# A change to a kernel

A Trainium2 kernel in raw Bass. Each change is traced through the code before it is run; then its result is given, and at the end why.

## The inputs

From the reference program:

~~~python
D_MODEL = 1024
BATCH = 1
SEQ = 1024
DEPTH = 1
DEC_BATCH = 8
DEC_SEQ = 1
PAST_LEN = 2048
PAGE_SIZE = 128
N_HEADS = 8
N_KV_HEADS = 2
GQA = N_HEADS // N_KV_HEADS
HEAD_DIM = 64
NSA_WIDTH = N_HEADS * HEAD_DIM
KV_WIDTH = 2 * N_KV_HEADS * HEAD_DIM
N_GATES = 3 * N_HEADS
CMP_LEN = 32
CMP_STRIDE = 16
CMP_RATIO = CMP_LEN // CMP_STRIDE
SEL_BLOCK = 64
N_SELECT = 16
WINDOW = 512
Q_BLOCK = 128
SSM_WIDTH = D_MODEL - NSA_WIDTH
SSM_GROUP = 16
SSM_GROUPS = SSM_WIDTH // SSM_GROUP
SSM_STATE = 64
MIX_WIDTH = NSA_WIDTH + SSM_WIDTH
IN_WIDTH = NSA_WIDTH + 3 * KV_WIDTH + N_GATES + SSM_WIDTH
D_FF = (D_MODEL * 11 // 4 + 127) // 128 * 128
CONV_W = 3
EPS = 1e-6
NEG = -1e30
BIG = 1e30
kernel_name = 'nsa_s5_hybrid_convffn_step'
~~~

The reference program's inputs, by name, type and shape:

~~~text
x_prompt: float32 [1, 1024, 1024]
x_sample: float32 [8, 1, 1024]
cache_kv_cmp: float32 [1, 160, 128, 2, 2, 64]
cache_kv_sel: float32 [1, 160, 128, 2, 2, 64]
cache_kv_win: float32 [1, 8, 512, 2, 2, 64]
state_ssm_re: float32 [1, 8, 32, 64]
state_ssm_im: float32 [1, 8, 32, 64]
state_ffn_conv: float32 [1, 8, 2, 5632]
page_table: int32 [8, 16]
norm_mix: float32 [1, 1024]
w_in: float32 [1, 1024, 1816]
pe_cmp: float32 [1, 2, 32, 64]
w_cmp: float32 [1, 2, 32, 64, 64]
ssm_a_re: float32 [1, 32, 64]
ssm_a_im: float32 [1, 32, 64]
ssm_log_dt: float32 [1, 32]
ssm_b_re: float32 [1, 32, 64, 16]
ssm_b_im: float32 [1, 32, 64, 16]
ssm_c_re: float32 [1, 32, 16, 64]
ssm_c_im: float32 [1, 32, 16, 64]
ssm_d: float32 [1, 512]
w_glu: float32 [1, 512, 1024]
b_glu: float32 [1, 1024]
w_out: float32 [1, 1024, 1024]
norm_ffn: float32 [1, 1024]
w_up: float32 [1, 1024, 5632]
conv_w: float32 [1, 3, 5632]
conv_b: float32 [1, 5632]
w_down: float32 [1, 2816, 1024]
norm_final: float32 [1024]
~~~

## The kernel

This version passes the check below. Parts that the changes do not touch are left out, as marked.

~~~python
import concourse.bass as bass
from concourse import mybir
F32 = mybir.dt.float32
F32R = mybir.dt.float32r
BF16 = mybir.dt.bfloat16
I32 = mybir.dt.int32
U32 = mybir.dt.uint32
ALU = mybir.AluOpType
ACT = mybir.ActivationFunctionType
AX = mybir.AxisListType
P = 128
D_MODEL = 1024
SEQ = 1024
NB = 8
TOK = SEQ + NB
TG = TOK // 3
# ... lines 17 to 20 left out
NSAW = NH * HD
KVW = 2 * NKV * HD
NGATE = 3 * NH
SSMW = D_MODEL - NSAW
# ... lines 25 to 33 left out
WIN = 512
G, PS, GC = 32, 64, 16
NJ = G // 2
CH = 8
NCH = SEQ // CH
# ... lines 39 to 51 left out
    def at(name, shape, dtype, offset):
        size = 4 if dtype in (F32, F32R, I32, U32) else 2
        for d in shape[1:]:
            size *= d
        assert BASE + offset + size <= nc.sbuf_usable_end, (name, offset, size)
        return nc.alloc_sbuf_tensor_at(name, shape, dtype, offset=BASE + offset), (offset + size + 31) // 32 * 32
    BASE = 16512
    k.at = at
    k.ident, o = at("ident", [P, P], F32, 0)
    k.ones, o = at("ones", [P, P], F32, o)
    k.identb, o = at("identb", [P, P], BF16, o)
    k.mask_new, o = at("mask_new", [P, P], BF16, o)
# ... lines 64 to 66 left out
    k.vcol, o = at("vcol", [P, 32], F32, o)
# ... lines 68 to 73 left out
    k.off_mix = o
    k.mixT, o = at("mixT", [P, KD, TOK], F32, o)
    k.off_u = o
    k.U, o = at("U", [P, G, CH, GC], F32, o)
    k.us, o = at("us", [NB, SSMW], F32, o)
    k.off_q = o
    k.qT, o = at("qT", [HD, NH, TOK], F32, o)
    k.off_kv = o
# ... lines 82 to 84 left out
    at = k.at
# ... lines 86 to 207 left out
    def invert(self, k, dve, before=0):
# ... lines 209 to 218 left out
        self.factor, _ = k.at(f"factor_{tag}", [P, TOK], F32, place)
# ... lines 220 to 238 left out
def stage_project(nc, k):
    at = k.at
# ... lines 241 to 296 left out
    with nc.Block() as block:
        @block.sync
        def _(sp):
# ... lines 300 to 337 left out
            for n, out in enumerate((k.dram["s_kv_cmp"], k.dram["s_kv_sel"], None)):
                dst = k.dram["s_kv_win"][0, :, WIN - 1] if out is None else out[0, :, 0]
# ... lines 340 to 353 left out
        def _(pe):
            scaling.multiply(pe)
            for j, (kind, t) in enumerate(JOBS):
                bank = 4 * (j % 2)
# ... lines 358 to 403 left out
                if (kind, t) in KK_JOBS:
# ... lines 405 to 410 left out
                    for a in range(4):
                        for n in range(2):
                            for g2 in range(2):
                                half = slice(PS * g2, PS * g2 + PS)
# ... lines 415 to 418 left out
        def leave(eng, copy, half, left, after):
            for j, (kind, t) in enumerate(JOBS):
                bank = 4 * (j % 2)
# ... lines 422 to 473 left out
        def _(dve):
# ... lines 475 to 477 left out
            def tt(o, a, b, op):
# ... lines 479 to 524 left out
            def chunk_powers():
# ... lines 526 to 531 left out
                for m in (1, 2, 4):
                    a = [k.pw[:, n, 1:m + 1] for n in range(2)]
                    b = [bc(k.pw[:, n, m], 1, m) for n in range(2)]
                    tmp = [k.pw_tmp[:, n, 0:m] for n in range(2)]
# ... lines 536 to 545 left out
            def inputs():
                dve.wait_ge(formed, C_T)
                link(dve.tensor_copy(k.CT[:].rearrange("p a j c -> p (a j c)"), k.ps[:, 7, :]))
                dve.wait_ge(b_in, 64)
                dve.wait_ge(k.x_spilled, 16)
                cmul(link, dve, [k.Bb[:, n] for n in range(2)], [bc(B(2 + n), 2, GC) for n in range(2)],
                     [k.Bin[:, n] for n in range(2)], small)
# ... lines 553 to 559 left out
            def turns(first, last):
# ... lines 561 to 563 left out
                E = [k.E_early[:, n] for n in range(2)]
                tmp = [k.early_tmp[:, 1, NJ * PS * n:NJ * PS * (n + 1)].rearrange("p (j c) -> p j c", c=PS) for n in range(2)]
# ... lines 566 to 628 left out
def plan_early(nc, k):
    at = k.at
    def kept(name, parts, width):
        return nc.dram_tensor(name, (parts, width), F32, kind="Internal").ap()
# ... lines 633 to 641 left out
    k.Bb, _ = at("Bb", [P, 2, NJ, GC], F32, tail)
    k.CT, _ = at("CT", [P, 2, NJ, GC], F32, tail + 2048)
    k.dd, _ = at("dd", [GC, G, GC], F32, tail + 4096)
    k.pw_tmp, _ = at("pw_tmp", [P, 2, 4, NJ], F32, tail + 6144)
# ... lines 646 to 655 left out
    k.Bw, _ = at("Bw", [P, 2, NJ, CH, GC], F32, 9216)
    k.early_tmp, _ = at("early_tmp", [P, 2, NJ * P], F32, 9216 + 16384)
    k.CW_early, _ = at("CW_early", [P, 2, NJ, CH + 1, GC], F32, 9216)
    k.bt_stage, _ = at("bt_stage", [P, 2, 512], F32, 9216 + 18432)
    k.kk_stage, _ = at("kk_stage", [GC, 8, P], F32, 9216 + 18432)
    k.w_c, _ = at("w_c", [P, 2, SUB // 2, 2, HD], F32, 9216 + 24576)
    k.uc_early, _ = at("uc_early", [P, G, NCH], F32, 9216)
    k.Cin, _ = at("Cin", [GC, 2, G, PS], F32, k.off_u)
    k.E_early, _ = at("E_early", [P, 2, NJ, NCH], F32, k.off_u)
# ... lines 665 to 671 left out
def stage_compress(nc, k):
    at = k.at
    k.tile, _ = at("tile", [P, 2, SUB, 2 * NKV, HD], F32, k.off_mix)
# ... lines 675 to 697 left out
    with nc.Block() as block:
        @block.sync
        def _(sp):
            for x in range(2):
                for h in range(NKV):
                    sp.dma_start(k.tile[NSUBP:NP_ROWS, 0, :, 2 * x + h, :],
                                 k.dram["pe_cmp"][0, x].rearrange("(r s) d -> r s d", r=2)).then_inc(prompt_in, 16)
            sp.wait_ge(*k.cmp_rows_stored)
            sp.dma_start(k.tile[0:NSUBP, 0].rearrange("n s c d -> n (s c d)"),
                         k.dram["p_kv_cmp"][0, 0].rearrange("(n s) x h d -> n (s x h d)", s=SUB)).then_inc(prompt_in, 16)
# ... lines 708 to 781 left out
        def _(act):
# ... lines 783 to 787 left out
            def shift(j, n):
# ... lines 789 to 791 left out
                act.activation(k.late[:, j % 2, :, :, 0:n],
                               k.ps[HD:P, 4 + 2 * (j % 2):6 + 2 * (j % 2), 0:2 * P].rearrange("p h (x n) -> p h x n", x=2)[:, :, :, 0:n],
                               ACT.Copy).then_inc(shifted, 1)
# ... lines 795 to 817 left out
def stage_attend(nc, k):
    at = k.at
# ... lines 820 to 824 left out
    k.kT, _ = at("kT", [P, 2, NKV, SEQ], F32R, k.off_mix)
    k.oacc, _ = at("oacc", [P, NT, NSAW], F32, k.off_mix + 4 * TOK * 4)
# ... lines 827 to 831 left out
    k.part, o = at("part", [P, GQA, HD], F32, o)
# ... lines 833 to 840 left out
    k.k_up, _ = at("k_up", [P, 4, 4 * P], F32R, o - 8192)
# ... lines 842 to 936 left out
        sel, win, _ = blocks_of(i)
# ... lines 938 to 989 left out
    for u, (step, _) in enumerate(FEEDS):
# ... lines 991 to 1018 left out
    with nc.Block() as block:
        @block.sync
        def _(sp):
# ... lines 1022 to 1033 left out
            sp.dma_start(k.BT[:].rearrange("p n j q -> p (n j q)"), k.bt_kept).then_inc(k.bt_back, 16)
            sp.dma_start(k.E[:].rearrange("p n j c -> p (n j c)"), k.e_kept).then_inc(k.e_back, 16)
            sp.wait_ge(s_valued, order_of["p value", 1, FILLS - 1, 1] + 1)
            sp.dma_start(k.uc[:].rearrange("p g n -> p (g n)"), k.u_kept).then_inc(k.u_back, 16)
        @block.tensor
        def _(pe):
# ... lines 1040 to 1066 left out
            for step in ORDER:
                kind, g, *rest = step
                i, kvh = GROUPS[min(g, len(GROUPS) - 1)]
                if kind == "look":
                    br, h0, nh, b_lo, b_hi = rest
# ... lines 1072 to 1094 left out
                elif kind == "turn":
                    pe.wait_ge(reduced, looks)
                    wait_bank(pe, looks)
                    pe.transpose(k.ps[0:ROWS, look_bank(looks), 0:P], k.top[:, g % 2].rearrange("p b h -> p (b h)"),
                                 k.ident[:]).then_inc(looked, 1)
# ... lines 1100 to 1222 left out
                elif kind == "o turn":
                    to_turn(step)
                    pe.wait_ge(s_weighed, order_of["o keep", g] + 1)
                    pe.transpose(k.ps[:, TURN, 0:P], k.o_row[:], k.ident[:]).then_inc(s_turned, 1)
        @block.scalar
        def _(act):
            act.activation(k.glog[:, 0:NT], k.kv[:, 0:NT, 3 * KVW:], ACT.Exp, scale=-1.0)
            act.activation(k.glog[0:NB, NT], k.kv[0:NB, NT, 3 * KVW:], ACT.Exp, scale=-1.0).then_inc(gated, 1)
            for c in range(4):
                act.wait_ge(k_turned, c + 1)
                act.activation(k.k_up[:, c], k.ps[:, c, :], ACT.Copy).then_inc(k_upper, 1)
                act.wait_ge(k_upper, c + 1)
                for kvh in range(NKV):
                    act.activation(k.kT[0:HD, c // 2, kvh, 4 * P * (c % 2):4 * P * (c % 2 + 1)], k.k_up[HD * kvh:HD * (kvh + 1), c],
                                   ACT.Copy).then_inc(k_split, 1)
            act.wait_ge(v_turned, 1)
            act.wait_ge(v_set, 1)
            act.activation(k.vc1[:, :, 0:HD], k.ps[:, 6, 0:P].rearrange("p (h d) -> p h d", h=NKV), ACT.Copy).then_inc(v_kept, 1)
            act.wait_ge(k.u_spilled, 16)
            act.activation(k.knT[:].rearrange("p a b -> p (a b)"), k.ps[:, 6, 2 * P:2 * P + 2 * NB], ACT.Copy).then_inc(v_kept, 1)
            def upper(g):
                if g >= 2:
                    act.wait_ge(scored, scores_to(g - 2, CMP))
                for half in range(2):
                    act.activation(k.q_up[HD * half:HD * half + HD, g % 2], q_of(g), ACT.Copy).then_inc(q_upper, 1)
            scores = values = 0
            for step in ORDER:
# ... lines 1250 to 1262 left out
                elif kind == "vc keep":
                    act.wait_ge(s_turned, order_of["vc turn", g] + 1)
                    act.activation(k.vcs[0:NCMP].rearrange("p b r -> p (b r)"), k.ps[0:NCMP, TURN, :], ACT.Copy).then_inc(s_kept, 1)
                elif kind == "key keep":
# ... lines 1267 to 1270 left out
                    act.activation(k.keyT[:, bb], k.ps[:, TURN, :], ACT.Copy).then_inc(s_kept, 1)
# ... lines 1272 to 1277 left out
                elif kind == "p keep":
# ... lines 1279 to 1282 left out
                    act.activation(k.pT[:].rearrange("p a r -> p (a r)"), k.ps[:, TURN, :], ACT.Copy).then_inc(s_kept, 1)
                elif kind == "new keep":
                    act.wait_ge(s_turned, order_of["new turn", g] + 1)
                    act.activation(k.dT[:].rearrange("b a r -> b (a r)"), k.ps[0:NB, TURN, 0:2 * P], ACT.Copy).then_inc(s_kept, 1)
# ... lines 1287 to 1378 left out
        def _(dve):
# ... lines 1380 to 1398 left out
            dve.sem_inc(gated, 1)
            link(dve.tensor_scalar(k.gates[:, 0, 0::3], k.gates[:, 0, 0::3], k.seen_cmp[:, 0:1], None, ALU.mult))
            for c in range(4):
                dve.wait_ge(k_upper, c + 1)
                for kvh in range(NKV):
                    rows = slice(HD * kvh, HD * (kvh + 1))
                    dve.tensor_tensor(k.kT[HD:P, c // 2, kvh, 4 * P * (c % 2):4 * P * (c % 2 + 1)], k.ps[rows, c, :],
                                      k.k_up[rows, c].bitcast(F32), ALU.subtract).then_inc(k_split, 1)
# ... lines 1407 to 1419 left out
            dve.tensor_tensor(k.kc[HD:P, :, 0:HD], kcp, k.kc[0:HD, :, 0:HD].bitcast(F32), ALU.subtract).then_inc(kc_split, 1)
# ... lines 1421 to 1431 left out
            for step in ORDER:
                kind, g, *rest = step
                i, kvh = GROUPS[min(g, len(GROUPS) - 1)]
                if kind == "look":
                    br, h0, nh, b_lo, b_hi = rest
# ... lines 1437 to 1443 left out
                elif kind == "merge":
# ... lines 1445 to 1447 left out
                    else:
                        dve.sem_inc(reduced, 1)
# ... lines 1450 to 1460 left out
                elif kind == "out":
# ... lines 1462 to 1475 left out
                    if br == SEL:
                        dve.sem_inc(added, 2)
                    else:
                        dve.tensor_tensor(acc, k.part[:], acc, ALU.add).then_inc(added, 2)
# ... lines 1480 to 1511 left out
                elif kind == "score keep":
                    f, = rest
                    dve.wait_ge(s_scored, order_of["key score", g, f] + 1)
                    if f < FILLS - 1:
                        dve.tensor_tensor(k.sbuf[:, 4 * P * f:4 * P * (f + 1)].rearrange("r (s a b) -> r s a b", s=4, b=4),
                                          k.ps[:, ROW, :].rearrange("r (s a b) -> r s a b", s=4, b=4),
                                          bc(bc(k.imp[:, 3, 0:NSEL - 1], 1, 4), 3, 4), ALU.add).then_inc(s_taken, 1)
# ... lines 1519 to 1532 left out
                elif kind == "o keep":
# ... lines 1534 to 1536 left out
                    dve.sem_inc(s_weighed, 1)
# ... lines 1538 to 1545 left out
def stage_turn_attention(nc, k):
# ... lines 1547 to 1549 left out
    with nc.Block() as block:
        @block.tensor
        def _(pe):
            for i in range(NT):
                for a in range(4):
                    mm = pe.transpose(k.ps[:, i, a * P:a * P + P], k.oacc[:, i, a * P:a * P + P], k.ident[:])
                mm.then_inc(turned, 1)
        @block.scalar
        def _(act):
            for i in range(0, NT, 2):
                act.wait_ge(turned, i + 1)
                act.activation(k.mixT[:, 0:4, i * P:i * P + P], k.ps[:, i, :].rearrange("p (a q) -> p a q", a=4), ACT.Copy)
        @block.vector
        def _(dve):
            for i in range(1, NT, 2):
                dve.wait_ge(turned, i + 1)
                dve.tensor_copy(k.mixT[:, 0:4, i * P:i * P + P], k.ps[:, i, :].rearrange("p (a q) -> p a q", a=4))
            dve.tensor_copy(k.mixT[:, 0:4, SEQ:TOK], k.osT[:])
def cmul(link, dve, out, a, b, tmp, conj=False):
    link(dve.tensor_tensor(tmp[0], a[0], b[0], ALU.mult))
    link(dve.tensor_tensor(tmp[1], a[1], b[1], ALU.mult))
    link(dve.tensor_tensor(out[0], tmp[0], tmp[1], ALU.add if conj else ALU.subtract))
    link(dve.tensor_tensor(tmp[0], a[0], b[1], ALU.mult))
    link(dve.tensor_tensor(tmp[1], a[1], b[0], ALU.mult))
    link(dve.tensor_tensor(out[1], tmp[0], tmp[1], ALU.subtract if conj else ALU.add))
def plan_ssm(nc, k):
    at = k.at
    k.BT, o = at("BT", [P, 2, NJ, P], F32, k.off_q)
    k.E, o = at("E", [P, 2, NJ, NCH], F32, o)
    k.uc, _ = at("uc", [P, G, NCH], F32, k.off_u)
    k.CW, o = at("CW", [P, 2, NJ, CH + 1, GC], F32, k.off_kv)
    k.TZ, o = at("TZ", [P, G, P], F32, o)
    k.off_tt = o
    k.tt, o = at("tt", [P, 2, NJ, NCH], F32, o)
    k.off_decay = o
    k.decay, o = at("decay", [P, NJ, NCH], F32, o)
    k.off_z = o
    k.Z, _ = at("Z", [P, 2, NJ, NCH], F32, o)
    k.H, o = at("H", [P, 2, NJ, NCH + 1], F32, o)
    k.PB, o = at("PB", [P, 9, NJ], F32, o)
    k.h0, o = at("h0", [P, 2, NB * NJ], F32, o)
    k.h1, o = at("h1", [P, 2, NJ * NB], F32, o)
    k.usT, o = at("usT", [GC, G, NB], F32, o)
# ... lines 1593 to 1608 stand in the diff
    cw_back = nc.alloc_semaphore("cw_back")
    pb_back = nc.alloc_semaphore("pb_back")
    h_in = nc.alloc_semaphore("h_in")
    k0_in = nc.alloc_semaphore("k0_in")
    w_in = nc.alloc_semaphore("w_glu_in")
    us_turned = nc.alloc_semaphore("us_turned")
    us_kept = nc.alloc_semaphore("us_kept")
    h_turned = nc.alloc_semaphore("h_turned")
# ... lines 1617 to 1622 stand in the diff
    h_made = nc.alloc_semaphore("h_made")
    ends_made = nc.alloc_semaphore("ends_made")
    ends_turned = nc.alloc_semaphore("ends_turned")
    ends_kept = nc.alloc_semaphore("ends_kept")
    ssm_out = nc.alloc_semaphore("ssm_out")
    ys_ready = nc.alloc_semaphore("ys_ready")
    ys_kept = nc.alloc_semaphore("ys_kept")
    y_ready = nc.alloc_semaphore("y_ready")
    y_kept = nc.alloc_semaphore("yt_kept")
# ... lines 1632 to 1642 stand in the diff
        def _(sp):
            sp.dma_start(k.PB[:].rearrange("p a j -> p (a j)"), k.pb_kept).then_inc(pb_back, 16)
            for n, h in enumerate((k.dram["state_ssm_re"], k.dram["state_ssm_im"])):
                sp.dma_start(k.hrow[:, n], h[0].rearrange("b (j g) p -> (b j) (g p)", g=2)).then_inc(h_in, 16)
            kk = k.kk_kept.rearrange("c (g q) -> c g q", q=P)
            sp.dma_start(k.K0[:], kk[:, :, 0:GC]).then_inc(k0_in, 16)
            sp.dma_start(k.CW[:].rearrange("p n j s c -> p (n j s c)"), k.cw_kept).then_inc(cw_back, 16)
            sp.wait_ge(zeroed, 1)
            for s in range(CH):
# ... lines 1652 to 1658 stand in the diff
                mm = pe.transpose(k.ps[0:GC, 0, g * NB:g * NB + NB], k.us[:, g * GC:g * GC + GC], k.ident[0:NB, 0:NB])
            mm.then_inc(us_turned, 1)
            pe.wait_ge(h_in, 32)
            for n in range(2):
                mm = pe.transpose(k.ps[:, 1, n * P:n * P + P], k.hrow[:, n], k.ident[:])
            mm.then_inc(h_turned, 1)
            pe.wait_ge(k.bt_back, 16)
            pe.wait_ge(k.u_back, 16)
            pe.wait_ge(us_kept, 1)
            pe.wait_ge(h_kept, 1)
            for n in range(2):
                for j in range(NJ):
                    for g2 in range(2):
                        mm = pe.matmul(k.ps[PS * g2:PS * g2 + PS, 4 * n + j // 4, j % 4 * P:j % 4 * P + P],
                                       k.BT[:, n, j, PS * g2:PS * g2 + PS], k.uc[:, 2 * j + g2, :], start=True, stop=True)
            mm.then_inc(bu, 1)
            pe.wait_ge(s_read, 1)
            for n in range(2):
# ... lines 1677 to 1705 stand in the diff
                    for g2 in range(2):
                        half = slice(PS * g2, PS * g2 + PS)
                        mm = pe.matmul(k.ps[:, 2 * (j // 4) + g2, j % 4 * P:j % 4 * P + P], k.H[half, n, j, 0:NCH],
                                       k.CW[half, n, j, 1:].rearrange("p s c -> p (s c)"), start=False,
# ... lines 1710 to 1743 stand in the diff
            pool.wait_ge(pb_back, 16)
# ... lines 1745 to 1750 stand in the diff
            act.activation(k.usT[:].rearrange("c g b -> c (g b)"), k.ps[0:GC, 0, 0:G * NB], ACT.Copy).then_inc(us_kept, 1)
# ... lines 1752 to 1762 stand in the diff
                for g2 in range(2):
                    for a in range(4):
# ... lines 1765 to 1787 stand in the diff
            link = Link(dve, st_link)
            dve.wait_ge(k.e_back, 16)
            E = [k.E[:, n] for n in range(2)]
            tmp = [k.tt[:, n] for n in range(2)]
# ... lines 1792 to 1813 stand in the diff
            h0 = [k.h0[:, n].rearrange("p (b j) -> p b j", j=NJ) for n in range(2)]
            A = [bc(k.PB[:, n], 1, NB) for n in range(2)]
            h1 = [k.h1[:, n].rearrange("p (b j) -> p b j", j=NJ) for n in range(2)]
            t2 = [k.decay[:, n].rearrange("p (b j) -> p b j", j=NJ) for n in range(2)]
            cmul(link, dve, h1, A, h0, t2)
# ... lines 1819 to 1833 stand in the diff
def stage_w_out(nc, k):
    at = k.at
    k.mix_rest, _ = at("mix_rest", [P, KD, TOK], F32R, k.off_mix)
    k.mix_up, o = at("mix_up", [P, KD, TOK], F32R, k.off_u)
    k.w_out_sb, o = at("w_out_sb", [P, KD, D_MODEL], F32, o)
    k.wo_split, o = at("wo_split", [P, 2, 2, KD, P], F32R, o)
    k.sq_ffn, o = at("sq_ffn", [P, 2, TOK], F32, o)
    mean = Mean(nc, "ffn")
    w_in = nc.alloc_semaphore("w_out_in")
    m_upper = nc.alloc_semaphore("m_upper")
    m_split = nc.alloc_semaphore("m_split")
    w_upper = nc.alloc_semaphore("wo_upper")
    w_rest = nc.alloc_semaphore("wo_rest")
    product = nc.alloc_semaphore("o_product")
    added = nc.alloc_semaphore("o_added")
    def columns(d):
        return k.w_out_sb[:, :, d * P:d * P + P]
    with nc.Block() as block:
        @block.sync
        def _(sp):
            for q in range(4):
                sp.dma_start(k.w_out_sb[:, :, 2 * P * q:2 * P * (q + 1)],
                             k.dram["w_out"][0].rearrange("(a p) n -> p a n", p=P)[:, :, 2 * P * q:2 * P * (q + 1)]).then_inc(w_in, 16)
                sp.wait_ge(w_in, 16 * (q + 1))
        @block.tensor
        def _(pe):
            for d in range(KD):
# ... lines 1861 to 1864 left out
                for a in range(KD):
                    if d == 0:
                        pe.wait_ge(m_split, a + 1)
                    for m, (wn, x) in enumerate(((0, k.mix_up), (0, k.mix_rest), (1, k.mix_up))):
                        for c in range(3):
                            mm = pe.matmul(k.ps[:, 4 * (d % 2) + c, 0:TG], k.wo_split[:, d % 2, wn, a, :],
                                           x[:, a, c * TG:c * TG + TG], start=(a == 0 and m == 0), stop=(a == KD - 1 and m == 2))
# ... lines 1872 to 1876 left out
        def _(act):
            def upper(d):
                act.wait_ge(w_in, 16 * (d // 2 + 1))
                if d >= 2:
                    act.wait_ge(product, d - 1)
                act.activation(k.wo_split[:, d % 2, 0], columns(d), ACT.Copy).then_inc(w_upper, 1)
            for a in range(KD):
                act.activation(k.mix_up[:, a], k.mixT[:, a], ACT.Copy).then_inc(m_upper, 1)
# ... lines 1885 to 1893 left out
        def _(pool):
            for d in range(KD):
                pool.wait_ge(w_upper, d + 1)
                pool.tensor_tensor(k.wo_split[:, d % 2, 1], columns(d), k.wo_split[:, d % 2, 0].bitcast(F32), ALU.subtract
                                   ).then_inc(w_rest, 1)
        @block.vector
        def _(dve):
            for a in range(KD):
                dve.wait_ge(m_upper, a + 1)
                dve.tensor_tensor(k.mix_rest[:, a], k.mixT[:, a], k.mix_up[:, a].bitcast(F32), ALU.subtract).then_inc(m_split, 1)
            dve.wait_ge(k.x_back, 16)
            for d in range(KD):
                dve.wait_ge(product, d + 1)
                x = k.xT[:, d].rearrange("p (c t) -> p c t", c=3)
                dve.tensor_tensor(x, k.ps[:, 4 * (d % 2):4 * (d % 2) + 3, 0:TG], x, ALU.add).then_inc(added, 1)
            mean.gather(k, dve)
def plan_ffn(nc, k):
    at = k.at
    k.h_rest, _ = at("h_rest", [P, KD, TOK], F32R, k.off_mix)
# ... lines 1913 to 1922 left out
    k.hist_row, _ = at("hist_row", [2 * NB, 2 * DFF], F32, o)
# ... lines 1924 to 1927 left out
def stage_ffn(nc, k):
# ... lines 1929 to 1968 left out
    with nc.Block() as block:
# ... lines 1970 to 1991 left out
        def _(pe):
# ... lines 1993 to 2010 left out
            def down(d):
                bank = (4, 0, 4, 0, 0, 4, 0, 4)[d]
                product(bank, lambda n: k.wd_split[:, n, d, :], lambda n: k.gated[:, n], True, True).then_inc(down_done, 1)
# ... lines 2014 to 2067 left out
        def _(act):
            act.dma_start(k.hist_row[:], k.dram["state_ffn_conv"][0].rearrange("b r n -> (b r) n")).then_inc(hist_in, 16)
            act.dma_start(k.dram["s_ffn_conv"][0, :, 0], k.dram["state_ffn_conv"][0, :, 1]).then_inc(hist_out, 16)
            act.dma_start(k.gain_row[:], k.dram["norm_final"].partition_broadcast(P)).then_inc(hist_out, 16)
            def upper(f, z, loaded):
                act.wait_ge(loaded, f * 16 + 16)
                act.activation(k.w_split[:, z, 0], k.w_raw[:, z], ACT.Copy).then_inc(w_upper, 1)
# ... lines 2075 to 2077 left out
            for a in range(KD):
                act.wait_ge(scaling.normed, a + 1)
                act.activation(k.h_up[:, a], k.mixT[:, a], ACT.Copy).then_inc(h_upper, 1)
# ... lines 2081 to 2084 left out
            def leave(f, z):
                act.wait_ge(up_done, f * 2 + (z + 1))
                src = k.ps[:, 4 * z:4 * z + 3, 0:TG]
                act.activation(k.hu[:, z, 2:].rearrange("p (c t) -> p c t", c=3), src, ACT.Copy).then_inc(left, 1)
# ... lines 2089 to 2091 left out
            def body(f, first, last):
# ... lines 2093 to 2104 left out
                act.activation(k.gated[:, 0], k.cv[:, 1], ACT.Copy).then_inc(gated_upper, 1)
# ... lines 2106 to 2108 left out
                act.activation(k.wd_split[:, 0], k.wd_raw[:], ACT.Copy).then_inc(w_upper, 1)
            steps(act, body)
            for n in range(NL):
                act.wait_ge(turned, n + 2)
                act.activation(k.last_row[:, 4 * P * n:4 * P * (n + 1)], k.ps[0:NB + 2, 3 + 4 * (n % 2), :], ACT.Copy).then_inc(kept, 1)
            act.wait_ge(kept, NL + 2)
            act.dma_start(k.dram["p_ffn_conv"][0, 0], k.last_row[0:2, :]).then_inc(out, 16)
            act.dma_start(k.dram["s_ffn_conv"][0, :, 1], k.last_row[2:, :]).then_inc(out, 16)
# ... lines 2117 to 2121 left out
        def _(pool):
            def rest(z):
                pool.tensor_tensor(k.w_split[:, z, 1], k.w_raw[:, z], k.w_split[:, z, 0].bitcast(F32), ALU.subtract).then_inc(w_rest, 1)
            def note(f, z):
                pool.wait_ge(left, f * 2 + (z + 1))
                pool.tensor_copy(k.last[:, at_step(f + z * NF), :].rearrange("p f t -> p (f t)"),
                                 k.hu[:, z, SEQ:TOK + 2]).then_inc(noted, 1)
# ... lines 2129 to 2131 left out
            def body(f, first, last):
# ... lines 2133 to 2141 left out
                pool.tensor_tensor(k.wd_split[:, 1], k.wd_raw[:], k.wd_split[:, 0].bitcast(F32), ALU.subtract).then_inc(w_rest, 1)
            steps(pool, body)
        @block.vector
        def _(dve):
            dve.sem_inc(added, 8)
# ... lines 2147 to 2156 left out
            def add(f, d):
                bank = (4, 0, 4, 0, 0, 4, 0, 4)[d]
                dve.wait_ge(down_done, f * 8 + (d - 7))
                x = k.xT[:, d].rearrange("p (c t) -> p c t", c=3)
                dve.tensor_tensor(x, k.ps[:, bank:bank + 3, 0:TG], x, ALU.add).then_inc(added, 1)
            def convolve(f, z):
# ... lines 2163 to 2165 left out
                for n, (w, done, value) in enumerate(((w1, own, f * 2 + (z + 2)), (w0, convolved, None))):
                    dve.scalar_tensor_tensor(k.cv[:, z, 0:SEQ], k.hu[:, z, 1 - n:SEQ + 1 - n], w, k.cv[:, z, 0:SEQ],
                                             ALU.mult, ALU.add)
                    dve.scalar_tensor_tensor(k.cv[:, z, SEQ:TOK], old[:, :, 1 - n], w, k.cv[:, z, SEQ:TOK],
                                             ALU.mult, ALU.add).then_inc(done, 1)
                    if value is not None:
                        dve.wait_ge(own, value)
            def body(f, first, last):
# ... lines 2174 to 2185 left out
                dve.tensor_tensor(k.gated[:, 1], k.cv[:, 1], k.gated[:, 0].bitcast(F32), ALU.subtract).then_inc(gated_rest, 1)
# ... lines 2187 to 2190 left out
def stage_results(nc, k):
    at = k.at
    k.y_row, o = at("y_row", [P, NT, D_MODEL], F32, k.off_u)
    k.ys_row, _ = at("ys_row", [NB, D_MODEL], F32, o)
    turned = nc.alloc_semaphore("y_turned")
    kept = nc.alloc_semaphore("y_kept")
    out = nc.alloc_semaphore("y_out")
    k.stores.append((out, 16 * (NT + 1)))
    with nc.Block() as block:
        @block.tensor
        def _(pe):
            for t in range(NT + 1):
                n = P if t < NT else NB
                for half in range(2):
                    if 2 * t + half >= 8:
                        pe.wait_ge(kept, 2 * t + half - 7)
# ... lines 2207 to 2211 left out
        def _(dve):
            dve.wait_ge(k.gain_in, 32)
            for t in range(NT + 1):
                n = P if t < NT else NB
                for half in range(2):
                    dve.wait_ge(turned, 2 * t + half + 1)
                    cols = slice(512 * half, 512 * half + 512)
                    dve.scalar_tensor_tensor(k.y_row[:, t, cols] if t < NT else k.ys_row[:, cols], k.ps[0:n, (2 * t + half) % 8, :],
                                             k.stat[0:n, 3, t:t + 1], k.gain_row[0:n, cols], ALU.mult, ALU.mult).then_inc(kept, 1)
        @block.sync
        def _(sp):
            for t in range(NT):
                sp.wait_ge(kept, 2 * t + 2)
                sp.dma_start(k.dram["y_prompt"][0, t * P:t * P + P, :], k.y_row[:, t]).then_inc(out, 16)
            sp.wait_ge(kept, 2 * NT + 2)
            sp.dma_start(k.dram["y_sample"].rearrange("b s d -> (b s) d"), k.ys_row[:]).then_inc(out, 16)
def build(nc, k, upto=99):
    k.ps = nc.alloc_psum_tensor("ps", [P, 8, 512], F32)
# ... lines 2230 to 2257 left out
def kernel(**inputs):
# ... lines 2259 to 2265 left out
    k.dram = {}
    for name in INPUTS:
        a = _np.ascontiguousarray(inputs[name])
        arrays[f"in_{name}"] = a
        k.dram[name] = nc.dram_tensor(f"in_{name}", a.shape, _mybir.dt.from_np(a.dtype), kind="ExternalInput").ap()
    for name, shape in OUTPUTS.items():
        k.dram[name] = nc.dram_tensor(f"out_{name}", shape, _mybir.dt.float32, kind="ExternalOutput").ap()
# ... lines 2273 to 2275 left out
~~~

## The check

Each version is built for the chip and then run in the instruction-level simulator with its race detector on. The run must end, and the outputs must be finite and agree with the reference within bounds. A version can fail by a data race, a semaphore race, a deadlock, NaN or inf, wrong values, a read of memory that it has not written, or a refusal by the build. The simulator fills memory that was never written with NaN and refuses most reads of bytes that still belong to an earlier tile.

## Change 1, to the kernel above

~~~diff
--- before.py
+++ after.py
@@ -1593,16 +1593,21 @@
     k.K0, o = at("K0", [GC, G, GC], F32, o)
     k.hrow, o = at("hrow", [P, 2, P], F32, o)
     k.ends, o = at("ends", [P, 3, 2, P], F32, o)
+    k.ysT, o = at("ysT", [P, 4, NB], F32, o)
     k.bt_back = nc.alloc_semaphore("bt_back")
     k.e_back = nc.alloc_semaphore("e_back")
     k.u_back = nc.alloc_semaphore("u_back")
 def stage_ssm(nc, k):
     at = k.at
     k.Y, _ = at("Y", [P, CH, SSMW], F32, k.off_tt)
-    k.w_glu_sb, o = at("w_glu_sb", [P, 4, 2 * SSMW], F32, k.off_q)
-    k.gT, _ = at("gT", [P, 4, TOK], F32, o)
+    k.w_glu_sb, o = at("w_glu_sb", [P, 4, 2, SSMW], F32, k.off_q)
+    k.w_glu_rest, _ = at("w_glu_rest", [P, 4, 2, SSMW], F32R, k.off_q)
+    k.w_glu_up, _ = at("w_glu_up", [P, 4, 2, SSMW], F32R, k.off_u)
+    k.g_up, _ = at("g_up", [P, 4, TOK], F32R, o)
+    k.g_rest, _ = at("g_rest", [P, 4, TOK], F32R, k.off_kv)
     k.ys, _ = at("ys", [NB, SSMW], F32, k.off_u + 16384)
     k.sig, _ = at("sig", [P, 2, TOK], F32, k.off_z)
+    k.half, _ = at("half", [P, 2, 2 * TOK], F32, k.off_mix + 4 * TOK * 4)
     k.x_back = nc.alloc_semaphore("x_back")
     zeroed = nc.alloc_semaphore("tz_zeroed")
     tz_in = nc.alloc_semaphore("tz_in")
@@ -1617,6 +1622,16 @@
     h_kept = nc.alloc_semaphore("h_kept")
     bu = nc.alloc_semaphore("bu")
     s_read = nc.alloc_semaphore("s_read")
+    z_half = nc.alloc_semaphore("z_half")
+    z_made = nc.alloc_semaphore("z_made")
+    scanned = nc.alloc_semaphore("scanned")
+    h_half = nc.alloc_semaphore("h_half")
+    tz_done = nc.alloc_semaphore("tz_done")
+    ys_turned = nc.alloc_semaphore("ys_turned")
+    ysT_kept = nc.alloc_semaphore("ysT_kept")
+    ysT_rest = nc.alloc_semaphore("ysT_rest")
+    wg_upper = nc.alloc_semaphore("wg_upper")
+    wg_rest = nc.alloc_semaphore("wg_rest")
     bus = nc.alloc_semaphore("bus")
     bus_read = nc.alloc_semaphore("bus_read")
     decayed = nc.alloc_semaphore("decayed")
@@ -1632,11 +1647,17 @@
     g_turned = nc.alloc_semaphore("g_turned")
     g_act = nc.alloc_semaphore("g_act")
     g_dve = nc.alloc_semaphore("g_dve")
+    g_split = nc.alloc_semaphore("g_split")
+    glu_gate = nc.alloc_semaphore("glu_gate")
     glu = nc.alloc_semaphore("glu")
     sigm = nc.alloc_semaphore("sigm")
     glu_out = nc.alloc_semaphore("glu_out")
     k.stores.append((ssm_out, 64))
     st_link = nc.alloc_semaphore("st_link")
+    def in_g(g, x, half):
+        return g[:, x, 0:SEQ].rearrange("p (n t) -> p n t", t=CH)[:, :, 4 * half:4 * half + 4]
+    def out_g(x, half):
+        return k.ps[:, 2 * (x % 2) + half, :].rearrange("p (t n) -> p n t", t=4)
     nc.clear_and_free_semaphores(k.attend_sems)
     with nc.Block() as block:
         @block.sync
@@ -1652,7 +1673,8 @@
                 sp.dma_start(k.TZ[GC * s:GC * s + GC, :, (CH - 1 - s) * GC:], kk[:, :, 0:(s + 1) * GC]).then_inc(tz_in, 16)
             sp.dma_start(k.xT[:].rearrange("p a t -> p (a t)"), k.x_kept).then_inc(k.x_back, 16)
             sp.wait_ge(bus, 1)
-            sp.dma_start(k.w_glu_sb[:], k.dram["w_glu"][0].rearrange("(a p) n -> p a n", p=P)).then_inc(w_in, 16)
+            sp.dma_start(k.w_glu_sb[:].rearrange("p a z n -> p a (z n)"), k.dram["w_glu"][0].rearrange("(a p) n -> p a n", p=P)
+                         ).then_inc(w_in, 16)
         @block.tensor
         def _(pe):
             for g in range(G):
@@ -1677,29 +1699,44 @@
                 for j in range(NJ):
                     for g2 in range(2):
                         c = (n * NJ + j) * NB
-                        mm = pe.matmul(k.ps[PS * g2:PS * g2 + PS, 0, c:c + NB], k.BT[0:GC, n, j, PS * g2:PS * g2 + PS],
+                        mm = pe.matmul(k.ps[PS * g2:PS * g2 + PS, 4, c:c + NB], k.BT[0:GC, n, j, PS * g2:PS * g2 + PS],
                                        k.usT[:, 2 * j + g2, :], start=True, stop=True)
             mm.then_inc(bus, 1)
             pe.wait_ge(cw_back, 16)
             pe.wait_ge(k0_in, 16)
             for j in range(NJ):
                 for g2 in range(2):
-                    pe.matmul(k.ps[0:NB, 2 + g2, j * GC:j * GC + GC], k.usT[:, 2 * j + g2, :], k.K0[:, 2 * j + g2, :],
+                    pe.matmul(k.ps[0:NB, 5 + g2, j * GC:j * GC + GC], k.usT[:, 2 * j + g2, :], k.K0[:, 2 * j + g2, :],
                               start=True, stop=False)
                 for n in range(2):
                     for g2 in range(2):
                         half = slice(PS * g2, PS * g2 + PS)
-                        mm = pe.matmul(k.ps[0:NB, 2 + g2, j * GC:j * GC + GC], k.h0[half, n, j::NJ], k.CW[half, n, j, 1],
+                        mm = pe.matmul(k.ps[0:NB, 5 + g2, j * GC:j * GC + GC], k.h0[half, n, j::NJ], k.CW[half, n, j, 1],
                                        start=False, stop=(n == 1))
             mm.then_inc(ys_ready, 1)
             pe.wait_ge(tz_in, 16 * CH)
+            pe.wait_ge(s_read, 2)
             pe.wait_ge(bus_read, 1)
+            def open_bank(bank):
+                pe.matmul(k.ps[:, bank, :], k.identb[:], k.mask_new[:, 0:1].broadcast_to([P, 512]), start=True, stop=False)
+            def inputs(g):
+                return pe.matmul(k.ps[:, 2 * (g // 8) + g % 2, g // 2 % 4 * P:g // 2 % 4 * P + P], k.uc[:, g, :], k.TZ[:, g, :],
+                                 start=False, stop=False)
+            for bank in range(4):
+                open_bank(bank)
+            for g in range(G // 2):
+                inputs(g)
             pe.wait_ge(ys_kept, 2)
-            for bank in range(8):
-                pe.matmul(k.ps[:, bank, :], k.identb[:], k.mask_new[:, 0:1].broadcast_to([P, 512]), start=True, stop=False)
-            for g in range(G):
-                pe.matmul(k.ps[:, 2 * (g // 8) + g % 2, g // 2 % 4 * P:g // 2 % 4 * P + P], k.uc[:, g, :], k.TZ[:, g, :],
-                          start=False, stop=False)
+            for a in range(4):
+                mm = pe.transpose(k.ps[:, 7, a * NB:a * NB + NB], k.ys[:, a * P:a * P + P], k.ident[0:NB, 0:NB])
+            mm.then_inc(ys_turned, 1)
+            for bank in range(4, 7):
+                open_bank(bank)
+            pe.wait_ge(ysT_kept, 1)
+            open_bank(7)
+            for g in range(G // 2, G):
+                mm = inputs(g)
+            mm.then_inc(tz_done, 1)
             for n in range(2):
                 pe.wait_ge(h_made, n + 1)
                 for j in range(NJ):
@@ -1710,34 +1747,34 @@
                                        stop=(n == 1 and j % 4 == 3))
                     if n and j % 4 == 3:
                         mm.then_inc(y_ready, 1)
-            pe.wait_ge(y_kept, 8)
-            for t in range(CH):
-                for a in range(4):
-                    mm = pe.transpose(k.ps[:, t, a * P:a * P + P], k.Y[:, t, a * P:a * P + P], k.ident[:])
+            for x in range(4):
+                pe.wait_ge(y_kept, 2 * (x + 1))
+                if x >= 2:
+                    pe.wait_ge(g_split, 2 * (x - 1))
+                for t in range(CH):
+                    mm = pe.transpose(k.ps[:, 2 * (x % 2) + t // 4, t % 4 * P:t % 4 * P + P], k.Y[:, t, x * P:x * P + P], k.ident[:])
                 mm.then_inc(g_turned, 1)
-            pe.wait_ge(g_act, 1)
-            for a in range(4):
-                mm = pe.transpose(k.ps[:, 0, a * NB:a * NB + NB], k.ys[:, a * P:a * P + P], k.ident[0:NB, 0:NB])
-            mm.then_inc(g_turned, 1)
-            pe.wait_ge(ends_made, 1)
-            pe.wait_ge(g_dve, 2)
-            for n in range(2):
-                pe.transpose(k.ps[0:NJ, 3, n * P:n * P + P], k.ends[:, 2, n, 0:NJ], k.ident[:])
-            for n in range(2):
-                mm = pe.transpose(k.ps[:, 3, (2 + n) * P:(3 + n) * P], k.ends[:, 0, n, :], k.ident[:])
-            mm.then_inc(ends_turned, 1)
-            pe.wait_ge(w_in, 16)
-            pe.wait_ge(g_act, 4)
-            pe.wait_ge(g_dve, 5)
+            pe.wait_ge(ysT_rest, 1)
             for b in range(4):
-                if b:
-                    pe.wait_ge(glu_out, b)
-                for z in range(2):
+                pe.wait_ge(wg_rest, b + 1)
+                for z in (1, 0):
+                    if b:
+                        pe.wait_ge(sigm if z else glu_out, b)
                     for a in range(4):
-                        for c in range(3):
-                            mm = pe.matmul(k.ps[:, 4 * z + c, 0:TG], k.w_glu_sb[:, a, z * SSMW + b * P:z * SSMW + (b + 1) * P],
-                                           k.gT[:, a, c * TG:c * TG + TG], start=(a == 0), stop=(a == 3))
-                mm.then_inc(glu, 1)
+                        if b == 0 and z == 1:
+                            pe.wait_ge(g_split, 2 * (a + 1))
+                        for m, (w, x) in enumerate(((k.w_glu_up, k.g_up), (k.w_glu_up, k.g_rest), (k.w_glu_rest, k.g_up))):
+                            for c in range(3):
+                                mm = pe.matmul(k.ps[:, 4 * z + c, 0:TG], w[:, a, z, b * P:(b + 1) * P], x[:, a, c * TG:c * TG + TG],
+                                               start=(a == 0 and m == 0), stop=(a == 3 and m == 2))
+                    mm.then_inc(glu_gate if z else glu, 1)
+                if b == 0:
+                    pe.wait_ge(ends_made, 1)
+                    for n in range(2):
+                        pe.transpose(k.ps[0:NJ, 7, n * P:n * P + P], k.ends[:, 2, n, 0:NJ], k.ident[:])
+                    for n in range(2):
+                        mm = pe.transpose(k.ps[:, 7, (2 + n) * P:(3 + n) * P], k.ends[:, 0, n, :], k.ident[:])
+                    mm.then_inc(ends_turned, 1)
         @block.gpsimd
         def _(pool):
             pool.memset(k.TZ[:], 0.0).then_inc(zeroed, 1)
@@ -1745,6 +1782,24 @@
             pool.tensor_copy(k.decay[:], bc(k.PB[:, 4], 2, NCH)).then_inc(decayed, 1)
             pool.wait_ge(decayed, 1)
             pool.memset(k.decay[:, :, 0:1], 0.0).then_inc(decayed, 1)
+            flat = lambda a: a.rearrange("p j c -> p (j c)")
+            pool.wait_ge(z_half, 1)
+            pool.tensor_tensor(k.Z[:, 0], k.tt[:, 0], k.tt[:, 1], ALU.add).then_inc(z_made, 1)
+            pool.wait_ge(scanned, 1)
+            pool.tensor_tensor(k.half[:, 0, 0:NJ * NCH], flat(k.E[:, 1]), flat(k.tt[:, 1]), ALU.mult).then_inc(h_half, 1)
+            pool.tensor_tensor(k.half[:, 1, 0:NJ * NCH], flat(k.E[:, 0]), flat(k.tt[:, 1]), ALU.mult).then_inc(h_half, 1)
+            pool.wait_ge(w_in, 16)
+            pool.wait_ge(tz_done, 1)
+            for b in range(4):
+                cols = slice(b * P, (b + 1) * P)
+                pool.tensor_copy(k.w_glu_up[:, :, :, cols], k.w_glu_sb[:, :, :, cols]).then_inc(wg_upper, 1)
+                pool.wait_ge(wg_upper, b + 1)
+                pool.tensor_tensor(k.w_glu_rest[:, :, :, cols], k.w_glu_sb[:, :, :, cols], k.w_glu_up[:, :, :, cols].bitcast(F32),
+                                   ALU.subtract).then_inc(wg_rest, 1)
+                if b == 0:
+                    pool.wait_ge(ysT_kept, 2)
+                    pool.tensor_tensor(k.g_rest[:, :, SEQ:TOK], k.ysT[:], k.g_up[:, :, SEQ:TOK].bitcast(F32), ALU.subtract
+                                       ).then_inc(ysT_rest, 1)
         @block.scalar
         def _(act):
             act.wait_ge(us_turned, 1)
@@ -1752,11 +1807,13 @@
             act.wait_ge(h_turned, 1)
             act.activation(k.h0[:].rearrange("p a b -> p (a b)"), k.ps[:, 1, 0:2 * P], ACT.Copy).then_inc(h_kept, 1)
             act.wait_ge(bus, 1)
-            act.activation(k.ends[:, 1].rearrange("p n q -> p (n q)"), k.ps[:, 0, 0:2 * P], ACT.Copy).then_inc(bus_read, 1)
+            act.activation(k.ends[:, 1].rearrange("p n q -> p (n q)"), k.ps[:, 4, 0:2 * P], ACT.Copy).then_inc(bus_read, 1)
             act.wait_ge(ys_ready, 1)
             for g2 in range(2):
                 act.activation(k.ys[:].rearrange("b (j g c) -> b g j c", g=2, c=GC)[:, g2],
-                               k.ps[0:NB, 2 + g2, 0:NJ * GC].rearrange("b (j c) -> b j c", c=GC), ACT.Gelu_apprx_tanh).then_inc(ys_kept, 1)
+                               k.ps[0:NB, 5 + g2, 0:NJ * GC].rearrange("b (j c) -> b j c", c=GC), ACT.Gelu_apprx_tanh).then_inc(ys_kept, 1)
+            act.wait_ge(ys_turned, 1)
+            act.activation(k.ysT[:], k.ps[:, 7, 0:4 * NB].rearrange("p (a n) -> p a n", a=4), ACT.Copy).then_inc(ysT_kept, 1)
             Y = k.Y[:].rearrange("p t (x a g c) -> p x g a t c", x=4, a=4, g=2)
             for x in range(4):
                 act.wait_ge(y_ready, x + 1)
@@ -1765,23 +1822,29 @@
                         ins = act.activation(Y[:, x, g2, a], k.ps[:, 2 * x + g2, a * P:a * P + P].rearrange("p (t c) -> p t c", c=GC),
                                              ACT.Gelu_apprx_tanh)
                     ins.then_inc(y_kept, 1)
-            for t in range(0, CH, 2):
-                act.wait_ge(g_turned, t + 1)
-                act.activation(k.gT[:, :, t:SEQ:CH], k.ps[:, t, :].rearrange("p (a n) -> p a n", a=4), ACT.Copy).then_inc(g_act, 1)
+            act.wait_ge(ysT_kept, 1)
+            act.activation(k.g_up[:, :, SEQ:TOK], k.ysT[:], ACT.Copy).then_inc(ysT_kept, 1)
+            for x in (2, 3):
+                act.wait_ge(g_turned, x + 1)
+                for half in range(2):
+                    act.activation(in_g(k.g_up, x, half), out_g(x, half), ACT.Copy).then_inc(g_act, 1)
+            def sigmoid(b):
+                act.wait_ge(glu_gate, b + 1)
+                if b >= 2:
+                    act.wait_ge(glu_out, b - 1)
+                act.activation(k.sig[:, b % 2].rearrange("p (c t) -> p c t", c=3), k.ps[:, 4:7, 0:TG], ACT.Sigmoid,
+                               bias=k.vcol[:, 28 + b:29 + b]).then_inc(sigm, 1)
+            sigmoid(0)
             act.wait_ge(ends_turned, 1)
-            act.activation(k.ends[0:NJ, 1], k.ps[0:NJ, 3, 0:2 * P].rearrange("p (n q) -> p n q", n=2), ACT.Copy).then_inc(ends_kept, 1)
-            act.activation(k.ends[:, 2], k.ps[:, 3, 2 * P:4 * P].rearrange("p (n q) -> p n q", n=2), ACT.Copy).then_inc(ends_kept, 1)
+            act.activation(k.ends[0:NJ, 1], k.ps[0:NJ, 7, 0:2 * P].rearrange("p (n q) -> p n q", n=2), ACT.Copy).then_inc(ends_kept, 1)
+            act.activation(k.ends[:, 2], k.ps[:, 7, 2 * P:4 * P].rearrange("p (n q) -> p n q", n=2), ACT.Copy).then_inc(ends_kept, 1)
             act.wait_ge(ends_kept, 2)
             for n, out in enumerate((k.dram["p_ssm_re"], k.dram["p_ssm_im"])):
                 act.dma_start(out[0, 0].rearrange("(j g) p -> j (g p)", g=2), k.ends[0:NJ, 1, n]).then_inc(ssm_out, 16)
             for n, out in enumerate((k.dram["s_ssm_re"], k.dram["s_ssm_im"])):
                 act.dma_start(out[0].rearrange("b (j g) p -> (b j) (g p)", g=2), k.ends[:, 2, n]).then_inc(ssm_out, 16)
-            for b in range(4):
-                act.wait_ge(glu, b + 1)
-                if b >= 2:
-                    act.wait_ge(glu_out, b - 1)
-                act.activation(k.sig[:, b % 2].rearrange("p (c t) -> p c t", c=3), k.ps[:, 4:7, 0:TG], ACT.Sigmoid,
-                               bias=k.vcol[:, 28 + b:29 + b]).then_inc(sigm, 1)
+            for b in range(1, 4):
+                sigmoid(b)
             act.wait_ge(ssm_out, 64)
         @block.vector
         def _(dve):
@@ -1792,22 +1855,45 @@
             dve.wait_ge(bu, 1)
             S = [k.ps[:, 4 * n:4 * n + 4, :].rearrange("p x (a c) -> p (x a) c", c=NCH) for n in range(2)]
             Z = [k.Z[:, n] for n in range(2)]
-            cmul(link, dve, Z, E, S, tmp, conj=True)
-            dve.sem_inc(s_read, 1)
+            flat = lambda a: a.rearrange("p j c -> p (j c)")
+            half = [k.half[:, n, 0:NJ * NCH] for n in range(2)]
+            shaped = [h.rearrange("p (j c) -> p j c", c=NCH) for h in half]
+            link(dve.tensor_tensor(tmp[1], E[1], S[1], ALU.mult))
+            dve.tensor_tensor(shaped[0], E[0], S[1], ALU.mult).then_inc(s_read, 1)
+            dve.tensor_tensor(tmp[0], E[0], S[0], ALU.mult).then_inc(z_half, 1)
+            dve.tensor_tensor(shaped[1], E[1], S[0], ALU.mult).then_inc(s_read, 1)
+            dve.wait_ge(s_read, 2)
+            link(dve.tensor_tensor(Z[1], shaped[0], shaped[1], ALU.subtract))
             dve.wait_ge(decayed, 2)
-            flat = lambda a: a.rearrange("p j c -> p (j c)")
-            for n in range(2):
-                link(dve.tensor_tensor_scan(flat(tmp[n]), flat(k.decay[:]), flat(Z[n]), 0.0, ALU.mult, ALU.add))
+            dve.wait_ge(z_made, 1)
+            dve.tensor_tensor_scan(flat(tmp[1]), flat(k.decay[:]), flat(Z[1]), 0.0, ALU.mult, ALU.add).then_inc(scanned, 1)
+            link(dve.tensor_tensor_scan(flat(tmp[0]), flat(k.decay[:]), flat(Z[0]), 0.0, ALU.mult, ALU.add))
+            dve.wait_ge(scanned, 1)
             H = [k.H[:, n, :, 1:] for n in range(2)]
             link(dve.memset(k.H[:, :, :, 0:1], 0.0))
             link(dve.tensor_tensor(k.decay[:], E[0], tmp[0], ALU.mult))
-            link(dve.tensor_tensor(H[0], E[1], tmp[1], ALU.mult))
-            link(dve.tensor_tensor(H[0], k.decay[:], H[0], ALU.subtract))
-            dve.sem_inc(h_made, 1)
-            link(dve.tensor_tensor(k.decay[:], E[0], tmp[1], ALU.mult))
-            link(dve.tensor_tensor(H[1], E[1], tmp[0], ALU.mult))
-            link(dve.tensor_tensor(H[1], k.decay[:], H[1], ALU.add))
-            dve.sem_inc(h_made, 1)
+            dve.wait_ge(h_half, 1)
+            dve.tensor_tensor(H[0], k.decay[:], shaped[0], ALU.subtract).then_inc(h_made, 1)
+            dve.wait_ge(h_made, 1)
+            link(dve.tensor_tensor(k.decay[:], E[1], tmp[0], ALU.mult))
+            dve.wait_ge(h_half, 2)
+            dve.tensor_tensor(H[1], k.decay[:], shaped[1], ALU.add).then_inc(h_made, 1)
+            dve.wait_ge(h_made, 2)
+            link(dve.tensor_copy(k.ends[:, 2, :, 0:NJ], k.H[:, :, :, NCH]))
+            def split(x):
+                dve.wait_ge(g_turned, x + 1)
+                if x == 0:
+                    dve.wait_ge(y_ready, 4)
+                for part in range(2):
+                    if x < 2:
+                        dve.tensor_copy(in_g(k.g_up, x, part), out_g(x, part)).then_inc(g_dve, 1)
+                        dve.wait_ge(g_dve, 2 * x + part + 1)
+                    else:
+                        dve.wait_ge(g_act, 2 * (x - 2) + part + 1)
+                    dve.tensor_tensor(in_g(k.g_rest, x, part), out_g(x, part), in_g(k.g_up, x, part).bitcast(F32), ALU.subtract
+                                      ).then_inc(g_split, 1)
+            for x in range(4):
+                split(x)
             dve.wait_ge(bus_read, 1)
             dve.wait_ge(h_kept, 1)
             dve.wait_ge(pb_back, 16)
@@ -1819,15 +1905,10 @@
             for n in range(2):
                 link(dve.tensor_tensor(k.ends[:, 0, n].rearrange("p (b j) -> p b j", j=NJ), h1[n],
                                        k.ends[:, 1, n].rearrange("p (j b) -> p b j", b=NB), ALU.add))
-            link(dve.tensor_copy(k.ends[:, 2, :, 0:NJ], k.H[:, :, :, NCH]))
             dve.sem_inc(ends_made, 1)
-            for t in range(1, CH, 2):
-                dve.wait_ge(g_turned, t + 1)
-                dve.tensor_copy(k.gT[:, :, t:SEQ:CH], k.ps[:, t, :].rearrange("p (a n) -> p a n", a=4)).then_inc(g_dve, 1)
-            dve.wait_ge(g_turned, CH + 1)
-            dve.tensor_copy(k.gT[:, :, SEQ:TOK], k.ps[:, 0, 0:4 * NB].rearrange("p (a n) -> p a n", a=4)).then_inc(g_dve, 1)
             for b in range(4):
                 dve.wait_ge(sigm, b + 1)
+                dve.wait_ge(glu, b + 1)
                 dve.scalar_tensor_tensor(k.mixT[:, 4 + b].rearrange("p (c t) -> p c t", c=3), k.ps[:, 0:3, 0:TG],
                                          k.vcol[:, 24 + b:25 + b], k.sig[:, b % 2].rearrange("p (c t) -> p c t", c=3),
                                          ALU.add, ALU.mult).then_inc(glu_out, 1)
~~~

### Trace

1. Hunks in order.
 - plan_ssm: `k.ysT` [P,4,NB], 128 bytes after `ends`.
 - stage_ssm: new aliases. `w_glu_sb` is reshaped at off_q and `w_glu_rest` sits over it. `w_glu_up` is at off_u, `g_up` at off_q+16384, `g_rest` at off_kv, `half` at off_mix+16512.
 - Twelve semaphores and the views `in_g`, `out_g`.
 - SP: the w_glu load takes a four-dim view.
 - PE: sample inputs move to bank 4, sample outputs to banks 5 and 6, ys turns to bank 7. Banks open in two batches. Y turns go per x, and the GLU becomes three F32R products with the gate first. The ends turns use bank 7.
 - Pool: Z[:,0], two products for H, the weight split, the tail rest.
 - ACT: ysT copies, g_up for x=2,3, `sigmoid`.
 - DVE: scan arithmetic rewritten, `split`, removal of the gT copies.

2. Sizes. BT is 16384 bytes at off_q, and E is 16384 at off_q+16384. CW is 18432 at off_kv, followed by TZ at off_kv+18432. tt (and Y) is 16384, decay 8192, Z and H share off_z. `g_up` takes 4*1032*4 = 16512 bytes, ending at off_q+32896, below off_kv = off_q+33024. `g_rest` ends at off_kv+16512, short of TZ. `half` is 2*2064*4 = 16512 and ends exactly at off_mix+33024. The growth is 128 bytes. The base of off_mix is in left-out lines, so the total cannot be formed. The total semaphore count is not printed either.

3. Arithmetic. The old conj product was Z0 = E0*S0+E1*S1, Z1 = E0*S1-E1*S0. Now tmp1 = E1*S1, tmp0 = E0*S0, and Pool adds them into Z0. shaped0 = E0*S1, shaped1 = E1*S0, and DVE subtracts. The values match. H0 = E0*t0-(E1*t1) and H1 = E1*t0+(E0*t1), with the bracketed terms from Pool, also match.

4. Can the scan over tmp[1] overwrite tt[:,1] while Pool still adds it? `dve.wait_ge(z_made, 1)` precedes the scan. Pool's add waits `z_half`, raised by the tmp[0] product; the tmp[1] product was linked before. Pool overwrites `half` only after `scanned` 1, and DVE's subtraction reading it was linked before that scan. Closed.

5. H lies over Z. The memset of H follows the linked second scan and `wait_ge(scanned, 1)`. Both scans have ended, Z is dead, and no Pool operation reads Z. The decay rewrite for H1 waits `h_made` 1, after H0 consumed decay. `h_half` 1 and 2 guard shaped[0] and shaped[1]. Nothing is left open here.

6. The `half` bytes were oacc. stage_turn_attention reads oacc and must precede the mixT[:,4+b] writes of the passing version, which use the same bytes; the blocks separate them. The later mixT[:,4+b] writes come on DVE after `h_made` 2, when both halves are consumed.

7. PSUM start. S[1] is banks 4-7. `s_read` 1 is raised by the second product, and the first is linked, so both S[1] reads are complete. PE then writes bank 4 and banks 5, 6. DVE reads banks 0-3 for the other two; PE waits `s_read` 2 before `open_bank(0..3)`. The two DVE reads of S[0] end in queue order, since the PSUM page calls this queue strict FIFO. ACT reads bank 4 under `bus`, and PE waits `bus_read` 1.

8. Does opening 4-7 meet a reader? Banks 5, 6: `ys_kept` 2. Bank 4: `bus_read`. Bank 7: the ys turns fill columns 0-31, ACT copies them, and `pe.wait_ge(ysT_kept, 1)` precedes `open_bank(7)`. inputs(g) for g=0 hits bank 0, g=15 bank 3, g=16 bank 4, g=31 bank 7, so each bank is opened first. Clearing bits in bank 7 by transposes happens before its group begins.

9. Y overwrites tt. ACT's first Y write needs `y_ready` 1, hence `h_made` 2, hence `h_half` 2; Pool's reads of tt and E are over. The same chain frees E for ACT's tail write of `g_up` and for DVE's own copies. CW under `g_rest`: DVE waits `y_ready` 4 explicitly, and Pool's tail write waits `ysT_kept` 2, which ACT raises after all four y_ready waits.

10. Turns. x=0 uses banks 0, 1 after `y_kept` 2 (Y banks 2x+g2 = 0, 1). x=1 uses 2, 3 after 4. x=2 returns to 0, 1 after `g_split` 2; x=3 to 2, 3 after 4. Column t%4*128+n maps through `out_g` to [n,t], and `in_g` gives position 8n+4*half+t. The old `t:SEQ:CH` gives the same position. Feature block x is Y columns x*128 onward, as the `(x a g c)` layout requires.

11. Could ACT and DVE meet in one bank at x=2? DVE waits `g_act` 1 before reading bank 0, while ACT may be in bank 1; `g_act` 2 precedes DVE in bank 1. For x=3 ACT waits `g_turned` 4, after `g_split` 4, so split(1) has left banks 2, 3. `g_dve` runs 1..4 and `g_act` 1..4, matching the waits. Each subtraction has one PSUM input.

12. Weights. The load waits `bus`, when BT's last matmul is done. Pool overwrites uc with `w_glu_up` only after `tz_done`, raised by g=31. `w_glu_rest` is written in place element for element, after `wg_upper` b+1. Pool touches SBUF only. PE waits `wg_rest` b+1; other column blocks are disjoint.

13. GLU, b=0: z=1 fills banks 4-6 after `y_kept` 8 and `g_split` 2..8, z=0 fills 0-2 after those reads. b=1: gate waits `sigm` 1, value waits `glu_out` 1. b=3: `sigm` 3, `glu_out` 3. start only at a=0,m=0 per bank, stop at a=3,m=2. All F32R operands are written under F32R names; tails come under `ysT_rest`. sig[:,b%2] is reused under `glu_out` b-1. sig covers H only after H's readers finished.

14. Ends and cycles. DVE raises `ends_made` after the splits and before any sigm wait; PE waits for it after both b=0 products. ACT runs sigmoid(0) first, then waits `ends_turned`; PE's b=1 needs only `sigm` 1. Pool's wait for `ysT_kept` 2 needs `y_ready` 4, whose Pool inputs were issued earlier. The H tail copy into ends[:,2] is linked before sig can land. No cycle appears.

15. Forecast: no fault is found. The riskiest new access is `g_rest` over CW with `g_up` over E, closed by `dve.wait_ge(y_ready, 4)` and the h_half/h_made chain. The remaining doubt lies in the unseen space total and semaphore count.

Verdict before the run: it passes the check (chance of passing: 85 in 100).

### Result

The version passed the check. It also gave the right result on a Trainium2 chip.

## Why change 1 passed

A near version failed with a data race:

~~~text
RaceCondition: Single-core race (core 0)
WRITE(g_up_8289) without proper synchronization with prior op READ(E_3272) which is Pool instruction #151, but this WRITE is only synchronized with Pool instructions through #147.
Prior Instruction I-9064 :  PL TensorTensor wait:S[scanned]>=1 out=[dt.float32@half_8294_set:[[4128, 128], [1, 2048]]] in=[dt.float32@E_3272_set+2048:[[4096, 128], [1, 2048]], dt.float32@tt_3276_set+2048:[[4096, 128], [1, 2048]]] op=AluOpType.mult  update:S[h_half]++1
[cut]
~~~

From that version to this one (the hunks that bear on the fault; 5 others are left out):

~~~diff
--- before.py
+++ after.py
@@ -1733,5 +1733,5 @@
             for bank in range(4, 7):
                 open_bank(bank)
-            pe.wait_ge(ysT_kept, 2)
+            pe.wait_ge(ysT_kept, 1)
             open_bank(7)
             for g in range(G // 2, G):
@@ -1815,6 +1814,5 @@
                                k.ps[0:NB, 5 + g2, 0:NJ * GC].rearrange("b (j c) -> b j c", c=GC), ACT.Gelu_apprx_tanh).then_inc(ys_kept, 1)
             act.wait_ge(ys_turned, 1)
-            for dst in (k.ysT[:], k.g_up[:, :, SEQ:TOK]):
-                act.activation(dst, k.ps[:, 7, 0:4 * NB].rearrange("p (a n) -> p a n", a=4), ACT.Copy).then_inc(ysT_kept, 1)
+            act.activation(k.ysT[:], k.ps[:, 7, 0:4 * NB].rearrange("p (a n) -> p a n", a=4), ACT.Copy).then_inc(ysT_kept, 1)
             Y = k.Y[:].rearrange("p t (x a g c) -> p x g a t c", x=4, a=4, g=2)
             for x in range(4):
@@ -1825,4 +1823,6 @@
                                              ACT.Gelu_apprx_tanh)
                     ins.then_inc(y_kept, 1)
+            act.wait_ge(ysT_kept, 1)
+            act.activation(k.g_up[:, :, SEQ:TOK], k.ysT[:], ACT.Copy).then_inc(ysT_kept, 1)
             for x in (2, 3):
                 act.wait_ge(g_turned, x + 1)
~~~

The bytes most at risk are those of `E`. `g_up` starts at off_q+16384, where `E` also starts. Its tail `k.g_up[:, :, SEQ:TOK]` is 32 bytes at 4096, 8224, 12352 and 16480 from that start. The first lies in `E[:,0]`, the next two in `E[:,1]`, and the last past `E`. Pool reads both halves in the two `h_half` products.

In the near version ACT wrote the tail right after `act.wait_ge(ys_turned, 1)`, which says nothing about those products. The message names this pair: WRITE(g_up) against READ(E) by Pool #151, the product that waits for `scanned`.

Here only `ysT` is copied at that point. The tail write follows the loop with `act.wait_ge(y_ready, x + 1)`. `y_ready` needs `h_made` 2, and DVE raises that only after `dve.wait_ge(h_half, 2)`; its own `E` reads come earlier in that chain. Since bank 7 is reopened before then, the late write reads `k.ysT`, and PE waits for `ysT_kept` 1. A wait for 2 there would close a cycle through `y_ready` (not run).

The deciding rule comes from the message and the code: an alias may be written only after a semaphore chain or a barrier covers every earlier read of the same bytes under the old name by another engine.

The trace in hindsight. Step 9 decided it: the tail write of `g_up` needs `y_ready`, hence `h_made` 2, hence `h_half` 2. Two side remarks are false, and neither bears on the verdict. Step 1 says that the w_glu load takes a four-dim view; the tile has four dims, but `rearrange("p a z n -> p a (z n)")` gives the load three. Step 14 says that PE's b=1 needs only `sigm` 1; its gate product needs `sigm` 1 and `wg_rest` 2, and its value product also waits for `glu_out` 1, as step 13 says. DVE raises `glu_out` 1 without waiting for `ends_turned`, so no cycle follows. Step 15 puts `dve.wait_ge(y_ready, 4)` first, but the tail write that failed in the near version is on ACT and is held by ACT's own `y_ready` waits, as step 9 says. Step 7 lets the first read of S[0] be covered by the later read's `s_read` increment on the ground of a FIFO queue, a thin basis for completion; the detector accepted it. Step 2 left the space total and semaphore count open because lines are left out; the result settles both.

To carry over. When a buffer is placed over one that another engine still reads, take each write to the new name, small tail writes included, and follow that engine's own waits back to the last read of the old name.
